# A change to a kernel

A Trainium2 kernel in raw Bass. Each change is traced through the code before it is run; then its result is given, and at the end why.

## The inputs

From the reference program:

~~~python
D_MODEL = 2048
BATCH = 1
SEQ = 256
DEPTH = 1
PLE_DIM = 256
CHUNK = 128
SGU_GROUPS = 8
SGU_GROUP_DIM = 128
SGU_WIDTH = SGU_GROUPS * SGU_GROUP_DIM
SB_HEADS = 8
SB_HEAD_DIM = 128
SB_WIDTH = SB_HEADS * SB_HEAD_DIM
Q_BLOCK = 128
FFN_HIDDEN = ((8 * D_MODEL + 3 * 256 - 1) // (3 * 256)) * 256
EPS = 1e-6
IN_COLS = 2 * SGU_WIDTH + 3 * SB_WIDTH + 2 * D_MODEL
N_MEM = 256
D_MIX = D_MODEL
D_CONV = 3 * D_MIX // 8
D_POOL = 3 * D_MIX // 8
D_XATT = D_MIX // 4
CONV_HEAD_DIM = 128
CONV_HEADS = D_CONV // CONV_HEAD_DIM
CONV_WIDTH = 3
POOL_WINDOWS = (2, 4, 8, 16)
POOL_GROUPS = len(POOL_WINDOWS)
POOL_GROUP_DIM = D_POOL // POOL_GROUPS
XATT_HEADS = 4
XATT_HEAD_DIM = D_XATT // XATT_HEADS
D_FF = ((8 * D_MODEL // 3 + 255) // 256) * 256
FFN_CONV_WIDTH = 3
D_IN = 3 * D_CONV + D_POOL + D_XATT
_drawn_inputs = setup_inputs
def setup_inputs(seed=0):
    out = dict(first_inputs(seed))
    for name, value in second_inputs(seed + 1).items():
        if name != "x":
            out[name + "_2"] = value
    return out
def setup_inputs(seed=0):
    import zlib
    import numpy as np
    out = dict(_drawn_inputs(seed))
    spreads = {}
    factors = {'sgu_norm_g': 4.246,
     'q_norm_g': 6.023,
     'k_norm_g': 6.213,
     'ple_norm_g': 6.022,
     'g_mem_2': 8.0,
     'pool_scale_2': 8.798,
     'ffn_conv_b_2': 26.861,
     'g_ffn_2': 5.13}
    for name, (base, spread) in spreads.items():
        noise = np.random.default_rng([zlib.crc32(name.encode()), seed]).standard_normal(out[name].shape)
        drawn = base * np.exp(spread * noise) if base else spread * noise
        out[name] = __import__('jax').numpy.asarray(drawn.astype(out[name].dtype))
    for name, factor in factors.items():
        out[name] = (out[name] * factor).astype(out[name].dtype)
    return out
~~~

## The kernel

This version passes the check below. Parts that the changes do not touch are left out, as marked.

~~~python
from contextlib import ExitStack
import numpy as np
import concourse.bass as bass
from concourse import mybir
P = 128
T = 256
D = 2048
FF = 5632
KF = FF // P
# ... lines 10 to 17 stand in the diff
F32 = mybir.dt.float32
# ... lines 19 to 25 stand in the diff
COL = {}
for _name, _n in GAINS:
    COL[_name] = sum(n for _, n in GAINS[:len(COL)])
NCONST = sum(n for _, n in GAINS)
POOL_TILES = ((0, 0), (0, 1), (1, 0), (1, 1), (1, 2), (2, 1), (2, 2))
MIX_ORDER = (12, 14, 0, 6, 8, 10, 2, 4)
class Queue:
    def __init__(self, sem):
        self.sem = sem
        self.n = 0
        self.ops = []
        self.waited = {}
    def wait(self, tokens):
        for token in tokens:
            if token is None:
                continue
            if isinstance(token, list):
                self.wait(token)
                continue
            sem, value = token
            if self.waited.get(sem.name, 0) < value:
                self.waited[sem.name] = value
                self.ops.append(lambda e, s=sem, v=value: e.wait_ge(s, v))
    def do(self, fn, *tokens):
        self.wait(tokens)
        self.n += 1
        self.ops.append(lambda e: fn(e).then_inc(self.sem, 1))
        return (self.sem, self.n)
    def plain(self, fn, *tokens):
        self.wait(tokens)
# ... lines 56 to 59 left out
class Loads:
    def __init__(self, queue):
        self.queue = queue
        self.count = {}
    def load(self, sem, dst, src, *tokens):
        self.count[sem.name] = self.count.get(sem.name, 0) + 16
        self.queue.plain(lambda e: e.dma_start(dst, src).then_inc(sem, 16), *tokens)
        return (sem, self.count[sem.name])
class Parts:
    def __init__(self, hi, lo, n):
        self.hi = hi
        self.lo = lo
        self.ready = [None] * n
class Chunk:
    def __init__(self, kind, after):
        self.kind = kind
        self.after = after
        self.drained = []
        self.last = None
        self.done = None
def two_block_kernel(nc, t, out):
    with ExitStack() as ctx:
        def sem(name):
            return ctx.enter_context(nc.semaphore(name))
# ... lines 84 to 88 left out
        def view(name, shape, offset, dt=F32):
            return nc.alloc_sbuf_tensor_at(name, shape, dt, offset=offset)
# ... lines 91 to 96 left out
        o_b = reserve(90112)
# ... lines 98 to 104 left out
        assert NCONST * 4 <= 2560 and place[0] <= nc.sbuf_usable_end
        raw = view("raw", [P, RAW, G], o_raw)
        wh = view("wh", [P, RING, G], o_wh, FR)
        wl = view("wl", [P, RING, G], o_wl, FR)
        X = view("X", [P, 2, D], o_x)
        cst = view("cst", [P, NCONST + 1], o_c)
        mats_r = view("mats", [P, 3, P], o_m, FR)
        mats = mats_r[:].bitcast(F32)
        stat = view("stat", [P, 64], o_r)
        part = view("part", [P, T], o_r + 2048)
        small = view("small", [P, 64], o_s)
        tmp = view("tmp", [P, 2048], o_t)
        Y = view("Y", [P, 1024], o_y)
        Z = view("Z", [P, 1024], o_z)
        YQ = Y.rearrange("p (q g c j) -> p q g c j", q=4, g=2, c=4)
        ZT = Z.rearrange("p (a g c j) -> p c g a j", a=4, g=2, c=4)
        ZA = Z.rearrange("p (a e) -> p a e", a=4)
        TA = tmp[:, 0:1024]
        ST = TA.rearrange("p (b c) -> p b c", b=2)
        TB = tmp[:, 1024:2048]
        strict = mats[:, 2, :]
        SUMS = stat[:, 0:8].rearrange("p (b n) -> p b n", b=2)
        HS = stat[:, 8:16]
        HV = stat[:, 16:24]
        HW = stat[:, 24:32]
        HR = stat[:, 32:40]
        RT = small[:, 0:2]
        RTM = small[:, 2:4]
# ... lines 133 to 138 stand in the diff
        SW = small[:, 48:64]
        XS = [[small[:, c + 2 * k:c + 2 * k + 2] for k in range(4)] for c in (24, 4)]
        def parts(name, off_hi, off_lo, n):
            return Parts(view(name + "_hi", [P, n, T], off_hi, FR), view(name + "_lo", [P, n, T], off_lo, FR), n)
        h1 = parts("h1", o_a, o_a + 16384, 16)
        x1g = parts("x1g", o_a, o_a + 16384, 16)
        x2g = parts("x2g", o_a, o_a + 16384, 16)
        x4g = parts("x4g", o_a, o_a + 16384, 16)
        K = 1024
        U = view("U", [P, 8, T], o_b)
        VS = view("VS", [P, 2, 1024], o_b + 8 * K)
# ... lines 150 to 156 stand in the diff
        mats_in = view("mats_in", [P, 3, P], o_b + 73 * K)
        tri = view("tri", [P, P], o_b + 72 * K)
        SG = view("SG", [P, 8, 2, 512], o_b)
        merged = parts("merged", o_b, o_b + 16 * K, 16)
        ya = parts("ya", o_b + 32 * K, o_b + 40 * K, 8)
        yb = parts("yb", o_b + 48 * K, o_b + 56 * K, 8)
        QN = view("QN", [P, 8, T], o_b + 64 * K)
        KN = view("KN", [P, 8, T], o_b + 72 * K)
        VA = view("VA", [P, 2, 1024], o_b + 80 * K)
        act1 = parts("act1", o_b, o_b + 44 * K, KF)
        act2 = parts("act2", o_b, o_b + 44 * K, KF)
        x3g = parts("x3g", o_b, o_b + 16 * K, 16)
        MR = view("MR", [P, 16, T], o_b + 32 * K)
        mix = parts("mix", o_b + 32 * K, o_b + 48 * K, 16)
        mg = parts("mg", o_b + 48 * K, o_b + 64 * K, 16)
        PR = view("PR", [P, 2, T], o_b + 80 * K)
        pp = parts("pp", o_b + 82 * K, o_b + 84 * K, 2)
        Z1 = view("Z1", [P, 10, T], o_b + 64 * K)
        KX = view("KX", [P, 4, T], o_a + 28 * K)
        VX = view("VX", [P, 2, 512], o_b + 80 * K)
        Z2 = view("Z2", [P, 12, T], o_a)
        pool = parts("pool", o_a + 16384, o_a + 16384 + 6 * K, 6)
        YX = view("YX", [P, 1024], o_a + 12 * K)
        ZX = view("ZX", [P, 1024], o_b + 74 * K)
        YXQ = YX.rearrange("p (q g c j) -> p q g c j", q=4, g=2, c=4)
        ZXT = ZX.rearrange("p (a g c j) -> p c g a j", a=4, g=2, c=4)
        ZXA = ZX.rearrange("p (a e) -> p a e", a=4)
        rows2 = view("rows2", [P, 2, 512], o_b + 84 * K)
        GF = view("GF", [P, D], o_a)
        FW = view("FW", [P, 4, T], o_b + 40 * K)
# ... lines 187 to 198 stand in the diff
        act = Queue(sem("s_act"))
# ... lines 200 to 206 stand in the diff
        granules = []
        todo = {}
        def at(step, fn):
            todo.setdefault(step, []).append(fn)
        def new_chunk(kind, after, bank=None):
            chunk = Chunk(kind, after)
# ... lines 213 to 220 left out
        def add_granules(chunk, src, operand, order, index, i0, i1):
            for i in range(i0, i1):
                granules.append((chunk, src[index, i], operand, order[i], i == 0, i == len(order) - 1))
# ... lines 224 to 227 left out
        def gemm_chunk(src, kind, operand, order, after=None, index=0, bank=None):
            chunk = new_chunk(kind, after, bank)
            add_granules(chunk, src, operand, order, index, 0, len(order))
            return chunk
        def gemm_pair(src, operand, order, afters, cuts=(0, 6, 8), within=None, then=(None, None)):
            pair = [new_chunk("N", after) for after in afters]
            for i0, i1 in zip(cuts, cuts[1:]):
                for n in range(2):
                    add_granules(pair[n], src, operand, order, n, i0, i1)
# ... lines 237 to 277 left out
            k = dve.do(lambda e: e.tensor_reduce(vt, SUMS, AX_X, ALU.add), norm["sq"])
# ... lines 279 to 288 left out
        def spread(step, j, src, src_tok, gname, dest, free, norm, gap=4):
            got = {}
            def first():
                got["hi"] = []
                for c in range(4 * j, 4 * j + 4):
                    got["hi"].append(act.do(lambda e, c=c: e.activation(dest.hi[:, c, :], src[:, c, :], ACT.Copy,
                                                                        scale=gain(gname, c)), src_tok(), free()))
# ... lines 296 to 317 left out
        def turn(step, src, *tokens):
            n = turned["n"]
            turned["n"] += 1
            for b in range(2):
                done = dve.do(lambda e, b=b: e.transpose(YQ[:, :, b].rearrange("p q c j -> p c q j"),
                                                         src[:, b, :].rearrange("p (c q j) -> p c q j", c=4, q=4)),
                              *tokens, turned["y"])
            there = moves.load(s_rows[n % 2], rows_out[n % 2], Y[:], done)
# ... lines 326 to 335 left out
        def split_turned(dest, c, tok):
            for h in range(2):
                hi_, lo_ = (tiles(x[:, c:c + 4, :])[:, :, h] for x in (dest.hi, dest.lo))
                hi = act.do(lambda e, o=hi_, h=h: e.copy(o, ZT[:, :, h]), tok)
                lo = dve.do(lambda e, o=lo_, i=hi_, h=h: e.tensor_tensor(o, ZT[:, :, h], i.bitcast(F32), ALU.subtract), hi)
            turned["z"] = lo
            for k in range(c, c + 4):
                dest.ready[k] = lo
        def tiles(x):
            return x.rearrange("p c (g a j) -> p c g a j", g=2, a=4)
        def unfold(s, n, tok, gname, dest, free, norm):
            s += norm["late"][n]
            g = {}
            xs = X[:, :, 512 * n:512 * n + 512]
# ... lines 350 to 352 left out
            def b():
                for i in range(4):
                    c = 4 * n + i
                    src, hi_, lo_ = ZT[:, i:i + 1], tiles(dest.hi[:, c:c + 1, :]), tiles(dest.lo[:, c:c + 1, :])
                    hi = act.do(lambda e, c=c, s=src, o=hi_: e.activation(o, s, ACT.Copy, scale=gain(gname, c)),
                                g["t"], free())
                    for h in range(2):
                        dest.ready[c] = dve.do(lambda e, c=c, s=src, o=lo_, i=hi_, h=h: e.scalar_tensor_tensor(
                            o[:, 0, h], s[:, 0, h], gain(gname, c), i[:, 0, h].bitcast(F32), ALU.mult, ALU.subtract), hi)
                turned["z"] = [hi, dest.ready[c]]
# ... lines 363 to 367 left out
        def residual(gname, dest, norm, free, n):
            def after(s, chunk):
                tok = [dve.do(lambda e, b=b: e.tensor_tensor(
                    X[:, b, 512 * n:512 * n + 512], banks(chunk)[b], X[:, b, 512 * n:512 * n + 512], ALU.add),
                    chunk.done, got_mats["x"]) for b in range(2)]
# ... lines 373 to 378 left out
        norm3 = {"rt": RT, "late": (0, 0, 0, 0)}
        norm4 = {"rt": RT, "late": (0, 3, 0, 0)}
        normm = {"rt": RTM}
# ... lines 382 to 389 stand in the diff
        pe.wait([t_zero, t_one])
        for i in range(WARM):
            pe.plain(lambda e: e.matmul(ps[:, 0, 0:P], warm[:], warm[:], start=True, stop=True))
# ... lines 393 to 406 stand in the diff
            def a():
                g["sq"] = act.do(lambda e: e.activation(sq, XT[:, 4 * j:4 * j + 4, :].rearrange("p k t -> p (k t)"),
                                                        ACT.Square), t_x[2 * j + 1], sq_tok.get(j - 2))
            def b():
                sq_tok[j] = part_tok["tb"] = fold(sq, j == 0, g["sq"], sq_tok.get(j - 1))
# ... lines 412 to 416 left out
        def constants():
            act.wait([got_mats["cst"]])
            dve.wait([got_mats["cst"]])
            got_mats["mats"] = act.do(lambda e: e.copy(mats_r[:], mats_in[:]), got_mats["raw"])
            got_mats["gq"] = dve.do(lambda e: e.tensor_scalar(gqs, gain("gq", 0), float(P) ** -0.5, None, ALU.mult))
# ... lines 422 to 425 left out
        def after_vsgu(n):
            def after(s, chunk):
                sl = slice(512 * n, 512 * n + 512)
# ... lines 429 to 431 left out
                def z():
                    for b in range(2):
                        tok.append(act.do(lambda e, b=b: e.activation(VS[:, b, sl], banks(chunk)[b],
                                                                      ACT.Gelu_apprx_tanh, scale=RT[:, b:b + 1]),
                                          chunk.done, norm1["tok"]))
# ... lines 437 to 440 left out
                def a():
                    g["sq"] = act.do(lambda e: e.activation(TA.rearrange("p (b c) -> p b c", b=2), VS[:, :, sl],
                                                            ACT.Square), tok)
                def b():
                    k = dve.do(lambda e: e.tensor_reduce(ss, TA.rearrange("p (g c) -> p g c", c=P), AX_X, ALU.add),
                               g["sq"])
# ... lines 447 to 462 left out
        def after_u(n):
            def after(s, chunk):
                rows = rows1[n]
                g = {}
                def a():
                    g["u"] = [act.do(lambda e, b=b: e.activation(rows[:, b, :], banks(chunk)[b], ACT.Gelu_apprx_tanh,
                                                                 scale=RT[:, b:b + 1]), chunk.done, norm1["tok"])
# ... lines 470 to 491 left out
        def sgu_pair(step, q):
# ... lines 493 to 501 left out
            def b():
                g["y"] = []
                for i in range(2):
                    gg = 2 * q + i
                    m = TA[:, i * T:(i + 1) * T].rearrange("p (b t) -> p b t", b=2)
                    tok = dve.do(lambda e, i=i, gg=gg, m=m: e.scalar_tensor_tensor(
# ... lines 508 to 515 left out
            def d():
                tok = dve.do(lambda e: e.tensor_tensor(ya.lo[:, 2 * q:2 * q + 2, :], U[:, 2 * q:2 * q + 2, :],
# ... lines 518 to 532 left out
                    k = dve.do(lambda e: e.tensor_reduce(HS, TB.rearrange("p (g c) -> p g c", c=P), AX_X, ALU.add), g["sq"])
# ... lines 534 to 564 left out
        def after_va(n):
            def after(s, chunk):
                sl = slice(512 * n, 512 * n + 512)
                tok = [act.do(lambda e, b=b: e.activation(VA[:, b, sl], banks(chunk)[b], ACT.Copy,
                                                          scale=RT[:, b:b + 1]), chunk.done) for b in range(2)]
# ... lines 570 to 586 left out
        for n in range(2):
            gemm_chunk(t["w_in"], "N", h1, pairs16, after_qk(KN, gain("gk", 0), n), 4 + n)
        for n in range(2):
            gemm_chunk(t["w_in"], "N", h1, pairs16, after_qk(QN, gqs, n), 6 + n)
        for n in range(2):
            gemm_chunk(t["w_in"], "N", h1, pairs16, after_va(n), 8 + n)
        attention_from = len(granules) + RING + 1
        for n in range(8):
            last_in = gemm_chunk(t["w_in"], "N", h1, pairs16, after_gate(n), 10 + n)
        LT = tmp[:, 0:384]
        def head(step, h):
            base = 384 + 768 * (h % 2)
            LB = tmp[:, base:base + 384]
            LM = tmp[:, base + 384:base + 768]
# ... lines 601 to 605 left out
            def f0():
                pe.do(lambda e: e.matmul(ps[:, 4, 0:256], KN[:, h, 0:P], QN[:, h, :], start=True, stop=True),
                      qk_tok, bank_free[4], got_mats["mats"])
                g["z"] = pe.do(lambda e: e.matmul(ps[:, 4, 256:384], KN[:, h, P:T], QN[:, h, P:T], start=True, stop=True))
            def f1():
                act.plain(lambda e: e.preload_act_table_set(LSET))
                g["a"] = act.do(lambda e: e.activation(LT, z, ACT.Abs), g["z"], qk_tok, head_tok.get("lt"), head_tok.get("t"))
                g["e"] = act.do(lambda e: e.activation(LT, LT, ACT.Exp, scale=-1.0), g["a"])
                g["l"] = act.do(lambda e: e.activation(LT, LT, ACT.Ln, bias=1.0), g["e"])
            def f2():
                g["lb"] = dve.do(lambda e: e.scalar_tensor_tensor(LB, z, 0.0, LT, ALU.min, ALU.subtract),
                                 g["l"], g["z"], head_tok.get(("o", h - 2)))
                head_tok["lt"] = g["lb"]
                g["lm"] = dve.do(lambda e: e.tensor_tensor(LM, LB, z, ALU.subtract), g["lb"])
                bank_free[4] = g["lm"]
                g["lmm"] = dve.do(lambda e: e.tensor_tensor(blocks, blocks, mask2, ALU.mult), g["lm"])
            def f2a():
                g["hi"] = act.do(lambda e: e.copy(TH[:], LM), g["lmm"], head_tok.get("t"))
            def f2b():
# ... lines 625 to 632 stand in the diff
                            stop=x is TL, skip_group_check=True))
                head_tok["t"] = g["t"]
            def f4():
                g["arg"] = dve.do(lambda e: e.tensor_tensor(LB, tail, LB, ALU.add), g["t"])
                bank_free[5] = g["arg"]
            def f5():
                g["w"] = act.do(lambda e: e.activation(LM, LB, ACT.Exp), g["arg"], g["t"])
            def f6():
                g["wm"] = dve.do(lambda e: e.tensor_tensor(blocks, blocks, mask2, ALU.mult), g["w"])
            def f7():
# ... lines 643 to 645 left out
                                                  start=False, stop=True, skip_group_check=True))
                head_tok[("o", h)] = g["o"]
            def f8():
                hi = dve.do(lambda e: e.tensor_copy(yb.hi[:, h, :], ps[:, 6, 0:T]), g["o"])
# ... lines 650 to 656 stand in the diff
            head(attention_from + 7 * h, h)
        def after_ua(n):
            def after(s, chunk):
                chunk.drained = ua_tok[n] = [dve.do(lambda e, b=b: e.tensor_tensor(
                    SG[:, n, b, :], banks(chunk)[b], SG[:, n, b, :], ALU.mult), chunk.done, sg_tok[n]) for b in range(2)]
            return after
        ua_tok = {}
        def after_ub(n):
            def after(s, chunk):
                tok = [dve.do(lambda e, b=b: e.tensor_tensor(ST[:, b, :], banks(chunk)[b], SG[:, 4 + n, b, :], ALU.mult),
                              chunk.done, sg_tok[4 + n], head_tok[("o", 7)], head_tok["lt"], st_tok.get("free"))
                       for b in range(2)]
                chunk.drained = list(tok)
                m = dve.do(lambda e: e.tensor_tensor(ST, ST, SG[:, n, :, :], ALU.add), tok, ua_tok[n])
# ... lines 671 to 683 left out
        after_o = [residual("ffn", x1g, norm2, lambda: last_in.done, n) for n in range(4)]
# ... lines 685 to 687 left out
        def after_ffn1(n):
            def after(s, chunk):
                g = {}
                h0 = T * (n % 2)
                def z():
                    g["s"] = [act.do(lambda e, b=b: e.activation(ST[:, b, h0:h0 + T], banks(chunk)[b][:, 0:T], ACT.Silu,
                                                                 scale=RT[:, b:b + 1]),
                                     chunk.done, norm2["tok"], st_tok.get("free")) for b in range(2)]
# ... lines 696 to 737 left out
        def after_ple(n):
            def after(s, chunk):
                def a():
                    tok = [dve.do(lambda e, b=b: e.tensor_tensor(ST[:, b, :], banks(chunk)[b], ST[:, b, :], ALU.mult),
# ... lines 742 to 745 left out
                    xt = st_tok["free"] = dve.do(lambda e: e.tensor_tensor(xs, xs, ST, ALU.add), tok)
# ... lines 747 to 758 left out
        def after_z(name, uses, scale, norm):
            def after(s, chunk):
# ... lines 761 to 766 left out
                def c():
                    z_tok[name] = []
                    turned["z"] = []
                    for i, (what, j) in enumerate(uses):
                        if what == "u":
                            tok = conv_tok[j] = dve.do(lambda e, i=i, j=j: e.tensor_tensor(
                                tiles(CU[:, j:j + 1, :]), ZT[:, 2 * i:2 * i + 1], ZT[:, 2 * i + 1:2 * i + 2], ALU.mult),
                                g["t"])
                        elif what == "cb":
                            for h in range(2):
                                tok = dve.do(lambda e, i=i, j=j, h=h: e.tensor_tensor(
# ... lines 778 to 791 left out
        for j, step in enumerate((5, 10, 18, 30)):
            spread(late_at + step, j, MR, lambda: got_mats["mr"], "mem", mg, lambda: out1.done, normm)
        kv_tok = {}
        def after_vx(s, chunk):
            kv_tok["v"] = [act.do(lambda e, b=b: e.activation(VX[:, b, :], banks(chunk)[b], ACT.Copy,
                                                              scale=RTM[:, b:b + 1]), chunk.done, normm["tok"])
# ... lines 798 to 808 left out
        xt_tok = {}
        def xpair(step, q):
# ... lines 811 to 819 left out
            def weights(i):
                top, shift, total, _ = XS[i]
                z = ps[:, 4 + i, :]
                m = dve.do(lambda e: e.tensor_reduce(top, z.rearrange("p (b m) -> p b m", b=2), AX_X, ALU.max), g["z", i])
                n_ = dve.do(lambda e: e.tensor_scalar(shift, top, -SC, None, ALU.mult), m, xt_tok.get(("e", i)))
                for b in range(2):
                    g["e", i] = act.do(lambda e, b=b: e.activation(
                        rows[:, b, i * T:(i + 1) * T], z[:, b * T:(b + 1) * T], ACT.Exp, bias=shift[:, b:b + 1], scale=SC,
                        accum_out=total[:, b:b + 1]), n_, xt_tok.get("rows"), xt_tok.get(("r", i)))
                bank_free[4 + i] = xt_tok["e", i] = g["e", i]
            def divide(i):
                _, _, total, inv = XS[i]
                r_ = xt_tok["r", i] = dve.do(lambda e: e.reciprocal(inv, total), g["e", i])
                for b in range(2):
                    g["p", i] = dve.do(lambda e, b=b: e.tensor_scalar(
                        rows[:, b, i * T:(i + 1) * T], rows[:, b, i * T:(i + 1) * T], inv[:, b:b + 1], None, ALU.mult), r_)
            def leave():
                for b in range(2):
                    done = dve.do(lambda e, b=b: e.transpose(
# ... lines 839 to 849 stand in the diff
                    h = 2 * q + i
                    for m in range(2):
                        g["o", i] = pe.do(lambda e, i=i, m=m, h=h: e.matmul(
                            ps[:, 6 + i, 0:T], VX[:, m, h * P:(h + 1) * P], ZXT[:, 2 * i + m], start=m == 0, stop=m == 1),
                            back, kv_tok["v"], bank_free[6 + i])
                xt_tok["o"] = g["o", 1]
            def split(i):
                h = 12 + 2 * q + i
                hi = dve.do(lambda e: e.tensor_copy(mix.hi[:, h, :], ps[:, 6 + i, 0:T]), g["o", i])
                mix.ready[h] = dve.do(lambda e: e.tensor_tensor(mix.lo[:, h, :], ps[:, 6 + i, 0:T],
                                                                mix.hi[:, h, :].bitcast(F32), ALU.subtract), hi)
                bank_free[6 + i] = mix.ready[h]
# ... lines 862 to 872 stand in the diff
        W2 = TB[:, T:2 * T]
        scr = part[:, 0:16]
        pt_tok = {}
        def pool_tile(step, i):
# ... lines 877 to 879 left out
            def a():
                k0 = dve.do(lambda e: e.tensor_tensor(W1[:, 1:], v[:, 1:], v[:, 0:T - 1], ALU.add),
                            z_tok[1], z_tok[2], part_tok["tb"], pt_tok.get(i - 1))
                g["k"] = [k0, dve.do(lambda e: e.tensor_copy(W1[:, 0:1], v[:, 0:1]))]
                g["at"] = (W1, W2, 2)
                widen(flags[:1])
            def widen(which):
                for f in which:
                    src, dst, sh = g["at"]
                    g["k"] = [
                        dve.do(lambda e, src=src, dst=dst, sh=sh, f=f: e.scalar_tensor_tensor(
                            dst[:, sh:], src[:, 0:T - sh], gain(f, i), src[:, sh:], ALU.mult, ALU.add), g["k"]),
                        dve.do(lambda e, src=src, dst=dst, sh=sh: e.tensor_copy(dst[:, 0:sh], src[:, 0:sh]))]
                    g["at"] = (dst, src, 2 * sh)
            def a3():
                src = g["at"][0]
                inv16 = cst[:, COL["inv16"] + 16 * i:COL["inv16"] + 16 * i + 16]
                k2 = dve.do(lambda e: e.tensor_tensor(scr, src[:, 0:16], inv16, ALU.mult), g["k"])
                k3 = dve.do(lambda e: e.scalar_tensor_tensor(v[:, 16:], src[:, 16:], gain("inv", i), v[:, 16:],
                                                             ALU.mult, ALU.subtract), g["k"])
                g["v"] = [k3, dve.do(lambda e: e.tensor_tensor(v[:, 0:16], scr, v[:, 0:16], ALU.subtract), k2)]
                pt_tok[i] = g["v"]
            def b():
                g["hi"] = act.do(lambda e: e.copy(pool.hi[:, i, :], v), g["v"], kv_last.done)
            def c():
                pool.ready[i] = dve.do(lambda e: e.tensor_tensor(pool.lo[:, i, :], v, pool.hi[:, i, :].bitcast(F32),
                                                                 ALU.subtract), g["hi"])
# ... lines 907 to 943 left out
        def after_pool(q):
            def after(s, chunk):
                bk = banks(chunk)
                for c in range(3):
                    src = bk[c // 2][:, (c % 2) * T:(c % 2 + 1) * T]
# ... lines 949 to 955 left out
                chunk.drained = [mix.ready[6 + 3 * q + 2]]
# ... lines 957 to 965 left out
        def after_ffn2(n):
            def after(s, chunk):
# ... lines 968 to 980 left out
                lo = act2.lo[:, 2 * n:2 * n + 2, :].rearrange("p k t -> p (k t)")
                def a():
                    g["c"] = [act.do(lambda e, c=c: e.activation(C[:, c, :], F[:, c, :], ACT.Identity,
                                                                 scale=gain("fconv", 176 + 4 * n + c),
                                                                 bias=gain("fbias", 4 * n + c)), g["f"], part_tok["tb"])
                              for c in range(4)]
                def b():
                    g["o"] = []
                    for c in range(4):
                        o = dve.do(lambda e, c=c: e.scalar_tensor_tensor(
                            C[:, c, 1:], F[:, c, 0:T - 1], gain("fconv", 88 + 4 * n + c), C[:, c, 1:],
                            ALU.mult, ALU.add), g["c"][c])
                        g["o"].append(o)
                def b2():
                    for c in range(4):
                        g["o"][c] = dve.do(lambda e, c=c: e.scalar_tensor_tensor(
                            C[:, c, 2:], F[:, c, 0:T - 2], gain("fconv", 4 * n + c), C[:, c, 2:],
                            ALU.mult, ALU.add), g["o"][c])
# ... lines 999 to 1006 left out
                def h():
                    tk = dve.do(lambda e: e.tensor_tensor(lo, TB[:, 0:512], hi.bitcast(F32), ALU.subtract), g["hi"])
                    act2.ready[2 * n] = act2.ready[2 * n + 1] = tk
# ... lines 1010 to 1018 left out
        fin = {}
        def load_gf():
            fin["gf"] = loads.load(s_gf, GF[:], t["gfin"].partition_broadcast(P), last_up.done)
# ... lines 1022 to 1027 stand in the diff
                tok = [dve.do(lambda e, b=b: e.tensor_tensor(X[:, b, sl], banks(chunk)[b], X[:, b, sl], ALU.add),
                              chunk.done) for b in range(2)]
                chunk.drained = list(tok)
                def a():
                    squares(n, tok, norm6)
                def b():
                    fin[n] = dve.do(lambda e: e.tensor_tensor(
                        X[:, :, sl], X[:, :, sl], GF[:, sl].unsqueeze(1).broadcast_to([P, 2, 512]), ALU.mult),
# ... lines 1036 to 1071 stand in the diff
            if i < HALVED:
                in_tok[i] = [loads.load((s_half, s_slot)[a][slot], raw[:, slot, 512 * a:512 * a + 512],
                                        granules[i][1][:, 512 * a:512 * a + 512]) for a in range(2)]
                return
            in_tok[i] = loads.load(s_slot[slot], raw[:, slot, :], granules[i][1], lo_tok[i - RAW] if i >= RAW else None)
        def multiply(i, order=((0, 0), (0, 1), (1, 0), (1, 1))):
            chunk, _, operand, k0, first, last = granules[i]
            r = i % RING
            bk = banks(chunk)
            need = [lo_tok[i]]
# ... lines 1082 to 1084 left out
            if chunk.bank >= 4:
                need += [x for x in (bank_free[chunk.bank], bank_free[chunk.bank + 1]) if x is not None]
            if chunk.kind == "P":
                tiles = [(k0 + a, c, wi) for wi, (a, c) in enumerate(POOL_TILES)]
# ... lines 1089 to 1095 stand in the diff
            assert all(x is not None for x in need)
            pe.wait(need)
            mms = []
            if chunk.kind == "N":
                for a, b in order:
                    k = k0 + a
                    w_hi = wh[:, r, 512 * a:512 * a + 512]
                    w_lo = wl[:, r, 512 * a:512 * a + 512]
                    x_hi = operand.hi[:, k, b * P:(b + 1) * P]
                    x_lo = operand.lo[:, k, b * P:(b + 1) * P]
                    start = first and a == 0
# ... lines 1107 to 1112 stand in the diff
                    dst = bk[c // 2][:, (c % 2) * T:(c % 2 + 1) * T]
                    w_hi = wh[:, r, P * wi:P * wi + P]
                    w_lo = wl[:, r, P * wi:P * wi + P]
                    start = first and c // 2 not in opened
                    opened.add(c // 2)
                    stop = last and all(c2 != c for _, c2, _ in tiles[n + 1:])
# ... lines 1119 to 1126 stand in the diff
            dst, lhs, rhs, start, stop = mms[-1]
            pe_tok[i] = pe.do(lambda e: e.matmul(dst, lhs, rhs, start=start, stop=stop, skip_group_check=True))
            chunk.done = pe_tok[i]
# ... lines 1130 to 1136 stand in the diff
                load_x(i)
            fetch(i)
        for i in range(RAW, 6):
            load_x(i)
        beside = {6: lambda: load_x(6), 7: lambda: load_x(7), 8: load_constants, 16: load_sgu}
        for q in range(4):
            beside[100 + 10 * q] = lambda q=q: load_rows(q)
        steps = max(max(todo) + 1, total + RING)
        s = 0
        while s < steps or todo:
# ... lines 1147 to 1155 stand in the diff
                free = pe_tok[s - RING] if s >= RING else None
                r, slot = s % RING, s % RAW
                hi = act.do(lambda e, r=r, slot=slot: e.copy(wh[:, r, :], raw[:, slot, :]), in_tok[s], free)
                lo_tok[s] = dve.do(lambda e, r=r, slot=slot: e.tensor_tensor(
                    wl[:, r, :], raw[:, slot, :], wh[:, r, :].bitcast(F32), ALU.subtract), hi)
# ... lines 1161 to 1180 left out
        def _(e):
            sp.run(e)
# ... lines 1183 to 1194 left out
def tiles_of(x):
    return np.ascontiguousarray(x.T.reshape(-1, P, x.shape[0]).transpose(1, 0, 2))
def stream(w, order=None):
# ... lines 1198 to 1201 left out
    return np.ascontiguousarray(v).reshape(n // 512, k // 256, P, 1024)
def paired(w):
    k, n = w.shape
    return np.ascontiguousarray(w.reshape(k, 2, n // 512, 256).transpose(0, 2, 1, 3)).reshape(k, n)
def columns(v):
    return v.reshape(-1, P).T
def kernel(**inputs):
# ... lines 1209 to 1211 left out
    i = {k: np.asarray(v) for k, v in inputs.items()}
    w_in = i["w_in"][0]
    cols = lambda a, b: w_in[:, a:b]
    w_in = np.concatenate([cols(1024, 2048), cols(0, 1024), cols(3072, 4096), cols(2048, 3072), cols(4096, 5120),
                           cols(5120, 9216)], axis=1)
    w2 = i["w_in_2"][0]
    tile = lambda base, j: w2[:, base + P * j:base + P * (j + 1)]
    cb, cc, cx = (lambda j: tile(0, j)), (lambda j: tile(768, j)), (lambda j: tile(1536, j))
    w2 = np.concatenate([w2[:, 3072:3584], w2[:, 2304:3072]] + [f(j) for j in range(6) for f in (cc, cx)] +
                        [cb(j) for j in range(6)], axis=1)
    pw = i["pool_w_2"][0]
    pool = np.zeros((2, 1, P, 1024), np.float32)
    for q in range(2):
        for wi, (a, c) in enumerate(POOL_TILES):
            for g in range(2):
                r0, r1 = max(P * a, 192 * g), min(P * a + P, 192 * g + 192)
                c0, c1 = max(P * c, 192 * g), min(P * c + P, 192 * g + 192)
                if r0 < r1 and c0 < c1:
                    pool[q, 0, r0 - P * a:r1 - P * a, P * wi + c0 - P * c:P * wi + c1 - P * c] = \
                        pw[2 * q + g, r0 - 192 * g:r1 - 192 * g, c0 - 192 * g:c1 - 192 * g]
# ... lines 1232 to 1238 stand in the diff
        (1.0 / window).astype(np.float32).T, (window >= 4).astype(np.float32).T, (window >= 8).astype(np.float32).T,
        (window >= 16).astype(np.float32).T,
        (1.0 / count).astype(np.float32).transpose(1, 0, 2).reshape(P, 96)], axis=1)
# ... lines 1242 to 1247 stand in the diff
        "tri": (r <= c).astype(np.float32),
        "ws": np.ascontiguousarray(i["w_s"][0].transpose(2, 0, 1)), "bs": np.ascontiguousarray(i["b_s"][0]),
        "w_in": stream(w_in), "w_up_a": stream(i["w_up_a"][0]), "w_up_b": stream(i["w_up_b"][0]),
        "w_o": stream(i["w_o"][0]), "w_ffn_in": stream(paired(i["w_ffn_in"][0])), "w_ffn_out": stream(i["w_ffn_out"][0]),
# ... lines 1252 to 1257 left out
    t = {n: nc.dram_tensor("in_" + n, a.shape, _mybir.dt.from_np(a.dtype), kind="ExternalInput").ap()
         for n, a in arrays.items()}
    out = nc.dram_tensor("out_0", (P, 2, D), _mybir.dt.float32, kind="ExternalOutput").ap()
# ... lines 1261 to 1263 left out
    return np.ascontiguousarray(y.transpose(1, 0, 2)).reshape(1, T, D)
~~~

## The check

Each version is built for the chip and then run in the instruction-level simulator with its race detector on. The run must end, and the outputs must be finite and agree with the reference within bounds. A version can fail by a data race, a semaphore race, a deadlock, NaN or inf, wrong values, a read of memory that it has not written, or a refusal by the build. The simulator fills memory that was never written with NaN and refuses most reads of bytes that still belong to an earlier tile.

## Change 1, to the kernel above

~~~diff
--- before.py
+++ after.py
@@ -10,8 +10,8 @@
 EPS = 1e-6
 RAW = 4
 RING = 4
-WARM = 12
-HALVED = 3
+WARM = 8
+HALVED = 4
 G = 1024
 ALU = mybir.AluOpType
 ACT = mybir.ActivationFunctionType
@@ -19,7 +19,7 @@
 FR = mybir.dt.float32r
 AX_X = mybir.AxisListType.X
 GAINS = (
-    ("attn", 16), ("gq", 1), ("gk", 1), ("sgu", 8), ("ffn", 16), ("ple", 16), ("mix", 16), ("mem", 16),
+    ("gq", 1), ("gk", 1), ("sgu", 8), ("ffn", 16), ("ple", 16), ("mix", 16), ("mem", 16),
     ("ffn2", 16), ("conv", 18), ("pscale", 6), ("fconv", 264), ("fbias", 88),
     ("inv", 6), ("m4", 6), ("m8", 6), ("m16", 6), ("inv16", 96),
 )
@@ -133,6 +133,7 @@
         SS = small[:, 4:20]
         gqs = cst[:, NCONST:NCONST + 1]
         one = stat[:, 40:41]
+        BASE = stat[:, 42:44]
         vt = small[:, 20:22]
         wt = small[:, 22:24]
         SV = small[:, 32:48]
@@ -150,7 +151,9 @@
         WS = view("WS", [P, 8, P], o_b + 16 * K)
         BS = view("BS", [P, 8, P], o_b + 20 * K)
         rows1 = [view(f"rows1{i}", [P, 2, 512], o_b + (24 + 4 * i) * K) for i in range(2)]
-        XT = view("XT", [P, 16, T], o_b + 32 * K)
+        XG = view("XG", [P, 16 + 16 * T], o_b + 32 * K)
+        X0 = XG[:, 0:16 + T]
+        XT = XG[:, 16:].rearrange("p (k t) -> p k t", k=16)
         TH = view("TH", [P, 384], o_r + 1024, FR)
         TL = view("TL", [P, 384], o_t, FR)
         warm = view("warm", [P, P], o_b + 60 * K)
@@ -187,12 +190,12 @@
         s_slot = [sem(f"s_slot{i}") for i in range(RAW)]
         s_half = [sem(f"s_half{i}") for i in range(HALVED)]
         s_in = [sem(f"s_in{i}") for i in range(8)]
-        s_attn, s_cst, s_mats, s_misc, s_late, s_mem, s_out, s_x, s_gf = (sem(n) for n in (
-            "s_attn", "s_cst", "s_mats", "s_misc", "s_late", "s_mem", "s_out", "s_x", "s_gf"))
+        s_attn, s_cst, s_mats, s_misc, s_late, s_mem, s_out, s_out2, s_x, s_gf = (sem(n) for n in (
+            "s_attn", "s_cst", "s_mats", "s_misc", "s_late", "s_mem", "s_out", "s_out2", "s_x", "s_gf"))
         s_turn = [sem(f"s_turn{i}") for i in range(4)]
         s_rows = [sem(f"s_rows{i}") for i in range(2)]
         s_xrows, s_xturn = sem("s_xrows"), sem("s_xturn")
-        rows_x = nc.dram_tensor("rows_x", (P, 1024), F32, kind="Internal").ap()
+        rows_x = nc.dram_tensor("rows_x", (2, P, 1024), F32, kind="Internal").ap()
         rows_out = nc.dram_tensor("rows", (2, P, 1024), F32, kind="Internal").ap()
         sp = Queue(sem("s_sp"))
         pe = Queue(sem("s_pe"))
@@ -200,7 +203,7 @@
         dve = Queue(sem("s_dve"))
         gp = Queue(sem("s_gp"))
         loads = Loads(sp)
-        early = Loads(act)
+        beside_act = Loads(act)
         moves = Loads(gp)
         def gain(name, i):
             return cst[:, COL[name] + i:COL[name] + i + 1]
@@ -382,8 +385,8 @@
         norm5 = {"rt": RT, "late": (0, 4, 2, 0)}
         norm6 = {"rt": RT}
         LSET = "natural_log_exp_and_others"
-        t_attn = early.load(s_attn, cst[:, 0:16], t["cst"][:, 0:16])
-        t_x = [early.load(s_in[0], XT[:, 0:2, :], t["xt"][:, 0:2, :])]
+        t_first = beside_act.load(s_attn, X0, t["x0"])
+        t_x = [beside_act.load(s_in[0], XT[:, 1, :], t["xt"][:, 1, :])]
         act.plain(lambda e: e.preload_act_table_set("gelu_apprx_tanh_and_others"))
         t_zero = dve.do(lambda e: e.memset(warm[:], 0.0))
         t_one = dve.do(lambda e: e.memset(one, 1.0))
@@ -393,14 +396,16 @@
         def load_x(j):
             t_x.append(loads.load(s_in[j], XT[:, 2 * j:2 * j + 2, :], t["xt"][:, 2 * j:2 * j + 2, :]))
         got_mats = {}
-        act.wait([t_attn])
-        dve.wait([t_attn])
+        act.wait([t_first])
+        dve.wait([t_first])
         def first_x(c):
-            hi = act.do(lambda e: e.activation(h1.hi[:, c, :], XT[:, c, :], ACT.Copy, scale=gain("attn", c)), t_x[c // 2])
+            src, scale = X0[:, 16:] if c == 0 else XT[:, c, :], X0[:, c:c + 1]
+            hi = act.do(lambda e: e.activation(h1.hi[:, c, :], src, ACT.Copy, scale=scale), t_x[c // 2] if c else None)
             h1.ready[c] = dve.do(lambda e: e.scalar_tensor_tensor(
-                h1.lo[:, c, :], XT[:, c, :], gain("attn", c), h1.hi[:, c, :].bitcast(F32), ALU.mult, ALU.subtract), hi)
+                h1.lo[:, c, :], src, scale, h1.hi[:, c, :].bitcast(F32), ALU.mult, ALU.subtract), hi)
+            return hi
         for c in range(2 * HALVED, 16):
-            at(c // 2, lambda c=c: first_x(c))
+            at(c // 2 - 1, lambda c=c: first_x(c))
         def first_sum(j):
             sq = TB if j % 2 == 0 else TA
             g = {}
@@ -625,8 +630,7 @@
                 g["lo"] = dve.do(lambda e: e.tensor_tensor(TL[:], LM, TH[:].bitcast(F32), ALU.subtract), g["hi"])
             def f3():
                 pe.wait([g["lo"], bank_free[5]])
-                for dst, m, src in ((slice(0, T), 1, slice(0, T)), (slice(P, T), 0, slice(T, 384)),
-                                    (slice(T, 384), 1, slice(T, 384))):
+                for dst, m, src in ((slice(0, 384), 1, slice(0, 384)), (slice(P, T), 0, slice(T, 384))):
                     for x in (TH, TL):
                         g["t"] = pe.do(lambda e, dst=dst, m=m, src=src, x=x: e.matmul(
                             ps[:, 5, dst], mats_r[:, m, :], x[:, src], start=x is TH and dst.start != P,
@@ -650,7 +654,7 @@
                 yb.ready[h] = dve.do(lambda e: e.tensor_tensor(yb.lo[:, h, :], ps[:, 6, 0:T],
                                                                yb.hi[:, h, :].bitcast(F32), ALU.subtract), hi)
                 bank_free[6] = yb.ready[h]
-            for i, f in zip((0, 1, 3, 4, 5, 7, 8, 9, 10, 12, 13), (f0, f1, f2, f2a, f2b, f3, f4, f5, f6, f7, f8)):
+            for i, f in zip((0, 1, 3, 4, 5, 7, 8, 9, 10, 14, 15), (f0, f1, f2, f2a, f2b, f3, f4, f5, f6, f7, f8)):
                 at(step + i, f)
         head_tok = {}
         for h in range(8):
@@ -839,11 +843,11 @@
                         YXQ[:, :, b].rearrange("p q c j -> p c q j"),
                         rows[:, b, :].rearrange("p (c q j) -> p c q j", c=4, q=4)), g["p", 0], g["p", 1], xt_tok.get("y"))
                 xt_tok["rows"] = done
-                g["there"] = xt_tok["y"] = moves.load(s_xrows, rows_x, YX[:], done)
+                g["there"] = xt_tok["y"] = moves.load(s_xrows, rows_x[q], YX[:], done)
             def bring():
                 for i in range(4):
                     back[:] = [moves.load(s_xturn, ZXA[32 * i:32 * i + 32],
-                                          rows_x[:, 256 * i:256 * i + 256].rearrange("(a i) e -> i a e", a=4),
+                                          rows_x[q, :, 256 * i:256 * i + 256].rearrange("(a i) e -> i a e", a=4),
                                           g["there"], xt_tok.get("o"))]
             def output():
                 for i in range(2):
@@ -862,11 +866,11 @@
             at(step, scores)
             at(step + 5, leave)
             at(step + 8, bring)
-            at(step + 12, output)
+            at(step + 14, output)
             for i in range(2):
                 at(step + 1 + i, lambda i=i: weights(i))
                 at(step + 3 + i, lambda i=i: divide(i))
-                at(step + 13 + i, lambda i=i: split(i))
+                at(step + 15 + i, lambda i=i: split(i))
         for q in range(2):
             xpair(x_at + 1 + 8 * q, q)
         W1 = TB[:, 0:T]
@@ -1022,6 +1026,8 @@
         at(len(granules) + RING, load_gf)
         def store(b, c0, c1, tok):
             fin["out"] = loads.load(s_out, out[:, b, c0:c1], X[:, b, c0:c1], tok)
+        def store_beside(b, c0, c1, tok):
+            fin["out2"] = beside_act.load(s_out2, out[:, b, c0:c1], X[:, b, c0:c1], tok)
         def after_down(n):
             def after(s, chunk):
                 sl = slice(512 * n, 512 * n + 512)
@@ -1036,36 +1042,41 @@
                         norm6["sq"], fin["gf"])
                 at(s + 1, a)
                 at(s + 2, b)
+                def base():
+                    k = dve.do(lambda e: e.tensor_reduce(BASE, SUMS[:, :, 0:3], AX_X, ALU.add), norm6["sq"])
+                    fin["base"] = dve.do(lambda e: e.tensor_scalar(BASE, BASE, 1.0 / D, EPS, ALU.mult, ALU.add), k)
                 if n == 2:
+                    at(s + 3, base)
                     at(s + 3, lambda: act.plain(lambda e: e.preload_act_table_set("sqrt_and_others")))
             def last(s, chunk):
                 sl = slice(1536, 2048)
                 for b in range(2):
                     finish_rows(b, sl, dve.do(lambda e, b=b: e.tensor_tensor(
                         X[:, b, sl], banks(chunk)[b], X[:, b, sl], ALU.add), (chunk.half, chunk.done)[b]))
-                sp.wait([fin["out"]])
+                sp.wait([fin["out"], fin["out2"]])
             return after if n < 3 else last
         def finish_rows(b, sl, tok):
             v, w, r = vt[:, b:b + 1], wt[:, b:b + 1], RT[:, b:b + 1]
             sq = act.do(lambda e: e.activation(TB[:, 512 * b:512 * b + 512], X[:, b, sl], ACT.Square,
                                                accum_out=SUMS[:, b, 3:4]), tok)
-            k = dve.do(lambda e: e.tensor_reduce(v, SUMS[:, b, :], AX_X, ALU.add), sq)
-            k = dve.do(lambda e: e.tensor_scalar(v, v, 1.0 / D, EPS, ALU.mult, ALU.add), k)
+            k = dve.do(lambda e: e.scalar_tensor_tensor(v, SUMS[:, b, 3:4], 1.0 / D, BASE[:, b:b + 1], ALU.mult, ALU.add),
+                       sq, fin["base"])
             done = inverse(r, v, w, act.do(lambda e: e.activation(r, v, ACT.Sqrt), k))
-            def by_act(c0, c1):
-                store(b, c0, c1, act.do(lambda e: e.activation(X[:, b, c0:c1], X[:, b, c0:c1], ACT.Copy, scale=r),
+            def by_act(where, c0, c1):
+                where(b, c0, c1, act.do(lambda e: e.activation(X[:, b, c0:c1], X[:, b, c0:c1], ACT.Copy, scale=r),
                                         done, fin[2]))
             store(b, 1024, 1536, dve.do(lambda e: e.tensor_scalar(X[:, b, 1024:1536], X[:, b, 1024:1536], r, None,
                                                                   ALU.mult), done, fin[2]))
-            by_act(0, 512)
+            by_act(store, 0, 512)
             store(b, 1536, 2048, dve.do(lambda e: e.scalar_tensor_tensor(X[:, b, sl], X[:, b, sl], r, GF[:, sl],
                                                                          ALU.mult, ALU.mult), done))
-            by_act(512, 1024)
+            by_act(store_beside, 512, 1024)
         for n in range(4):
             gemm_chunk(t["w_down"], "N", act2, pairs44, after_down(n), n)
         total = len(granules)
         lo_tok = [None] * total
         pe_tok = [None] * total
+        first_tok = {}
         in_tok = [None] * total
         def fetch(i):
             slot = i % RAW
@@ -1089,7 +1100,11 @@
             else:
                 tiles = [(k0 + a, c, 4 * a + c) for a in range(2) for c in range(4)]
             if i < HALVED:
-                halves = [(lo_tok[i][a], operand.ready[k0 + a]) for a in range(2)]
+                stages = {}
+                for a in range(2):
+                    stages[6 * a] = first_tok[i, a]
+                    stages[6 * a + 2] = [operand.ready[k0 + a]]
+                    stages[6 * a + 4] = [lo_tok[i][a]]
                 need = []
             else:
                 need += [operand.ready[k] for k in sorted({k for k, _, _ in tiles})]
@@ -1107,6 +1122,8 @@
                     stop = last and a == 1
                     mms += [(bk[b], x_hi, w_hi, start, False), (bk[b], x_hi, w_lo, False, False),
                             (bk[b], x_lo, w_hi, False, stop)]
+                if i < HALVED:
+                    mms = [mms[6 * a + 3 * b + part] for a in range(2) for part in (0, 2, 1) for b in range(2)]
             else:
                 opened = set()
                 for n, (k, c, wi) in enumerate(tiles):
@@ -1119,8 +1136,8 @@
                     mms += [(dst, w_hi, operand.hi[:, k, :], start, False), (dst, w_hi, operand.lo[:, k, :], False, False),
                             (dst, w_lo, operand.hi[:, k, :], False, stop)]
             for n, (dst, lhs, rhs, start, stop) in enumerate(mms[:-1]):
-                if i < HALVED and n % 6 == 0:
-                    pe.wait(halves[n // 6])
+                if i < HALVED:
+                    pe.wait(stages.get(n, []))
                 def one(e, a=(dst, lhs, rhs), s=start, p=stop):
                     return e.matmul(*a, start=s, stop=p, skip_group_check=True)
                 pe.plain(one)
@@ -1130,7 +1147,7 @@
         def load_rows(q):
             got_mats["x"] = loads.load(s_x, X[:, :, 512 * q:512 * q + 512], t["x"][:, :, 512 * q:512 * q + 512])
         def load_constants():
-            got_mats["cst"] = loads.load(s_cst, cst[:, 16:NCONST], t["cst"][:, 16:NCONST])
+            got_mats["cst"] = loads.load(s_cst, cst[:, 0:NCONST], t["cst"])
             got_mats["raw"] = loads.load(s_mats, mats_in[:], t["mats"])
         for i in range(RAW):
             if i > 0:
@@ -1147,9 +1164,10 @@
             if s < HALVED:
                 lo_tok[s] = []
                 for a in range(2):
-                    first_x(2 * s + a)
+                    x_hi = first_x(2 * s + a)
                     c = slice(512 * a, 512 * a + 512)
                     hi = act.do(lambda e, s=s, c=c: e.copy(wh[:, s, c], raw[:, s, c]), in_tok[s][a])
+                    first_tok[s, a] = [x_hi, hi]
                     lo_tok[s].append(dve.do(lambda e, s=s, c=c: e.tensor_tensor(
                         wl[:, s, c], raw[:, s, c], wh[:, s, c].bitcast(F32), ALU.subtract), hi))
             elif s < total:
@@ -1232,7 +1250,7 @@
     window = np.repeat(np.array([2, 4, 8, 16]), 192).reshape(6, P)
     count = np.minimum(np.arange(16)[None, None, :] + 1.0, window[:, :, None])
     cst = np.concatenate([
-        columns(i["attn_norm_g"]), columns(i["q_norm_g"]), columns(i["k_norm_g"]), columns(i["sgu_norm_g"]),
+        columns(i["q_norm_g"]), columns(i["k_norm_g"]), columns(i["sgu_norm_g"]),
         columns(i["ffn_norm_g"]), columns(i["ple_norm_g"]), columns(i["g_mix_2"]), columns(i["g_mem_2"]),
         columns(i["g_ffn_2"]), columns(i["conv_w_2"]), columns(i["pool_scale_2"]),
         columns(paired(i["ffn_conv_w_2"][0])), columns(paired(i["ffn_conv_b_2"])),
@@ -1242,6 +1260,7 @@
     r, c = np.arange(P)[:, None], np.arange(P)[None, :]
     arrays = {
         "x": np.ascontiguousarray(i["x"][0].reshape(2, P, D).transpose(1, 0, 2)), "gfin": i["g_final_2"],
+        "x0": np.concatenate([columns(i["attn_norm_g"]), tiles_of(i["x"][0])[:, 0]], axis=1),
         "xt": tiles_of(i["x"][0]), "p": tiles_of(i["p"][0, 0]), "mem": tiles_of(i["mem_2"][0]),
         "cst": np.ascontiguousarray(cst),
         "mats": np.ascontiguousarray(np.stack([np.ones((P, P)), r > c, r < c], axis=1).astype(np.float32)),
~~~

### Trace

1. Hunks in order.
- `WARM` 12→8, `HALVED` 3→4. `GAINS` loses "attn" (16 columns of `cst`).
- `BASE = stat[:, 42:44]`. `XG` covers `XT` plus 16 leading columns; `X0` is its head.
- New semaphore `s_out2`; `s_half` grows to 4; `rows_x` becomes (2, P, 1024). `early` is renamed `beside_act`.
- First loads become `X0` and `XT[:, 1, :]`; `first_x` takes its scale from `X0`, is issued one step earlier for c = 8 to 15, and returns `hi`.
- `f3`: three matmul groups become two in PSUM bank 5. `f7`, `f8` move to +14, +15.
- `xpair`: `rows_x[q]`; `output` at +14, `split` at +15, +16.
- Final norm: `base`, `store_beside`, a `scalar_tensor_tensor` for the variance.
- `multiply`: `stages` and a permuted `mms` for i < 4. `load_constants` loads all of `cst`. Host: `cst` without the attn columns, new array `x0`.

2. Does `XG` overrun a neighbour? It holds (16 + 4096)·4 = 16448 bytes from o_b + 32K, ending at 48K + 64. `warm` starts at 60K, `tri` at 72K, `mats_in` at 73K. The views at 48K are `yb.hi`, `mix.lo` and `mg.hi`, all written phases later; `f8` first writes `yb.hi` in the attention. `rows1` ends at 32K. No early view meets the 64 extra bytes.

3. Are the first bytes defined and ordered? `x0` is columns (128×16) beside tile 0 (128×256), matching `X0`'s 272 columns. `XT[:, 0, :]` is columns 16..271 of `XG`, so the `X0` DMA fills it and `s_in[0]` needs only tile 1. `act.wait([t_first])` and `dve.wait([t_first])` stand before every `first_x`, so c = 0 may pass None. For c = 1, ACT waits `t_x[0]`; DVE waits `hi`, whose completion implies it. `first_sum(0)` waits `t_x[1]`, while ACT's earlier `first_x` calls waited for tiles 0 and 1. These bytes are covered.

4. Does `first_x` at `c // 2 - 1` index a missing `t_x`? c = 8, 9 run at step 3 with `t_x[4]`; c = 10, 11 at step 4 with `t_x[5]`; both are issued before the loop. c = 12 at step 5 needs `t_x[6]`, and c = 14 at step 6 needs `t_x[7]`, which come from `beside` keys 6 and 7. The consumer of `beside` is in left-out lines 1161 to 1180. If keys count fetched granules (s + RAW), the loads are issued at steps 2 and 3; if they count steps, the list is too short. The preloop issues x loads along with `fetch(i)`, which agrees with the first reading, but the printed lines do not settle it. This remains a risk, not a finding.

5. Halved granules. Granule 3 loads halves on `s_half[3]` and `s_slot[3]`, each to 16. `fetch(7)` waits `lo_tok[3]`, now a list, which `Queue.wait` unpacks, and raises `s_slot[3]` to 32. With RING = 4 no ring slot is reused for s < 4, so dropping `free` at s = 3 is harmless.

6. Permuted matmuls. `mms` index is 6a + 3b + part. The new list for a = 0 is 0, 3, 2, 5, 1, 4: hi·hi for both banks, x_lo·w_hi for both, x_hi·w_lo for both. Stage 0 waits `first_tok` (x_hi and the wh copy), stage 2 the x_lo token, stage 4 the w_lo token. For a = 1, keys 6, 8, 10 all lie in `mms[:-1]` (0..10). Index 11 follows in queue order.
Does start stay first in each bank? Items 0 and 3 carry it and go to `bk[0]`, `bk[1]` first. The stop mark falls only on a `last` granule; a 2048-deep chunk has 8 granules, so granules 0 to 3 are not last. Accumulation is intact.

7. `f3`. Columns 0:384 get m = 1 times TH with start, then plus TL; columns 128:256 then add m = 0 times source 256:384. The old three groups gave the same sums. Output is 384 fp32, 1536 bytes, inside one bank. The old code's second start on columns 256:384 vanishes, so bits of columns 128:256 are cleared once and set by the first write; the later adds accumulate as the Trainium skill's PSUM page states for matmuls without `first_mm`.

8. `f7`/`f8` delay. For head h the output matmul is issued at 7h + 14, the step of head h+2's `f0`; `at` appended h's entry first. Head h+2 rewrites its half of `tmp` at +17 after waiting `("o", h)`, already set. Bank 6: `f8` of h at +15 precedes `f7` of h+1 at +21.
Head 7: with L granules before the gates, `f7` lands at L + RING + 64 and `f8` at L + RING + 65, just past the 64 gate granules. `yb.ready[7]` is needed only by the final up_b granule of a chunk, and `after_ub` waits `head_tok[("o", 7)]`. Whether an up chunk sits in banks 6, 7 is left out; the explicit `bank` parameter is not seen used there.

9. `xpair`. With s0 for q = 0: `leave` +5, `bring` +8, `output` +14, `split` +15, +16. For q = 1: `leave` +13, `bring` +16, `output` +22. `bring` of q = 1 overwrites `ZX` after `xt_tok["o"]`, set at +14. Had output moved past +16, that wait would have been stale; it did not. `leave` of q = 1 waits `xt_tok["y"]`, the first store of `YX`. Splitting `rows_x` by q separates the DRAM write of q = 1 from the reads of q = 0. `back` carries the last cumulative `s_xturn` count, so the full count covers all four moves.
`mix.ready[12..15]` come two steps later, at +15, +16, +23, +24; `MIX_ORDER` asks for them first. The distance to the mix gemm is in left-out lines.

10. Final norm. `BASE` columns 42, 43 clear `HR` (32:40) and `one` (40). `base` runs three steps after chunk 2, waits `norm6["sq"]` from step s+1, and reads only SUMS columns 0:3; column 3 is written by `finish_rows` later. Then v = SUMS[3]/D + (sum/D + EPS), the old value. Both operands are SBUF fp32 on the same partitions. The in-place `tensor_scalar` waits `k`; `finish_rows` waits `fin["base"]`, set a chunk (22 granules) earlier.

11. Stores. `store_beside` queues a DMA on ACT after waiting the ACT copy's own semaphore, so issue order is not relied on. The two stores raise `s_out2` to 32, and `sp.wait([fin["out"], fin["out2"]])` takes the totals of both streams. Column ranges are disjoint.

12. Constants. Host list and `GAINS` both drop attn, so offsets agree, and the load is `cst[:, 0:NCONST]` from the whole array. `gqs` at NCONST is outside it. `constants` waits `got_mats["cst"]` on both engines before the first printed use; the only printed use of "attn" was `first_x`, and it is gone.

13. Weighing: no printed line yields a fault. The riskiest new access is the early read of `X0` as both scale and tile, closed by `act.wait([t_first])` and `dve.wait([t_first])`. The remaining doubt is build order in left-out lines: `t_x[6]` at step 5, and the later tokens of `mix` and bank 6. The forecast is a pass.

Verdict before the run: it passes the check (chance of passing: 77 in 100).

### Result

The version passed the check. It also gave the right result on a Trainium2 chip.

## Why change 1 passed

A near version failed with a data race:

~~~text
RaceCondition: Single-core race (core 0)
WRITE(rows_x) without proper synchronization with prior op READ(rows_x) that updates s_xturn to 16, but this WRITE only waited on s_xturn >= 0. Both are SDMA packets (numbered per (queue, engine) ring, over the whole run, in the order their producers registered them): prior is packets on SWDGE queue 0 (qPoolDynamic) engines 0,1,2,3,4,5,6,7,8,9,10,11,12,13,14,15 (#182 on engine 0); current is packets on SWDGE queue 0 (qPoolDynamic) engines 0,1,2,3,4,5,6,7,8,9,10,11,12,13,14,15 (#190 on engine 0): the two DMAs spray these bytes over their engines differently (or the simulator does not know which [cut]
[cut]
~~~

From that version to this one:

~~~diff
--- before.py
+++ after.py
@@ -196,5 +196,5 @@
         s_rows = [sem(f"s_rows{i}") for i in range(2)]
         s_xrows, s_xturn = sem("s_xrows"), sem("s_xturn")
-        rows_x = nc.dram_tensor("rows_x", (P, 1024), F32, kind="Internal").ap()
+        rows_x = nc.dram_tensor("rows_x", (2, P, 1024), F32, kind="Internal").ap()
         rows_out = nc.dram_tensor("rows", (2, P, 1024), F32, kind="Internal").ap()
         sp = Queue(sem("s_sp"))
@@ -844,9 +844,9 @@
                         rows[:, b, :].rearrange("p (c q j) -> p c q j", c=4, q=4)), g["p", 0], g["p", 1], xt_tok.get("y"))
                 xt_tok["rows"] = done
-                g["there"] = xt_tok["y"] = moves.load(s_xrows, rows_x, YX[:], done)
+                g["there"] = xt_tok["y"] = moves.load(s_xrows, rows_x[q], YX[:], done)
             def bring():
                 for i in range(4):
                     back[:] = [moves.load(s_xturn, ZXA[32 * i:32 * i + 32],
-                                          rows_x[:, 256 * i:256 * i + 256].rearrange("(a i) e -> i a e", a=4),
+                                          rows_x[q, :, 256 * i:256 * i + 256].rearrange("(a i) e -> i a e", a=4),
                                           g["there"], xt_tok.get("o"))]
             def output():
~~~

The place most easily broken is the DRAM scratch of `xpair`. For q = 0, `bring` at +8 reads it; for q = 1, `leave` at 8 + 5 = +13 writes it. That store, `moves.load(s_xrows, rows_x[q], YX[:], done)`, waits only for the DVE transposes, and those never wait on `s_xturn` themselves.

The old schedule ordered the two indirectly. `output` at +12 waited `back` (all four reads), and `split(0)` at +13, waiting for `g["o", 0]`, was registered on DVE before the q = 1 `leave` of the same step. Its transposes, and so the store, came after the reads. This assumes a step's entries run in list order; that loop is left out.

The change moves `output` to +14 and `split` to +15, behind that `leave`. With one shared buffer the order is gone. The near version's message says so: a WRITE of `rows_x` waited only on `s_xturn >= 0`, against a READ that raises `s_xturn` to 16, the first of the four `bring` moves.

From the Trainium skill's DMA page: DMAs on one queue do not order each other's completion; and these two DMAs, as the message puts it, spray the shared bytes over their engines differently (or the simulator does not know how), so with one shared buffer this write needs a wait from which the completion of the reads follows. Here `rows_x` of shape `(2, P, 1024)`, indexed by q on both sides, gives each pass its own bytes, so no order is required.

The trace in hindsight. The forecast was right. Step 9 decided it: it put `leave` of q = 1 at +13 and `output` at +14, and closed the write with the split of `rows_x`. It did not say that `split(0)` had ordered the two before, and step 13 named `X0` as the riskiest access instead.

False: step 10, "set a chunk (22 granules) earlier". `base` runs at s + 3, so it is about 22 − 3 = 19 steps before `last`. The wait on `fin["base"]` holds either way.

Steps 4, 8 and 9 rested on left-out lines for `beside`, the up chunks and the mix gemm. The pass settles that the build finds `t_x[6]` and the later tokens in time.

To carry over. When a change delays the consumer of a scratch buffer past the next pass's writer, check whether an engine's queue order through that consumer was the only thing ordering the write after the earlier DMA reads; if so, the passes need separate bytes or another order after the reads, such as a wait on the reads' semaphore.
